# A change to a kernel

A Trainium2 kernel in Tile. Each change is traced through the code before it is run; then its result is given, and at the end why.

## The inputs

From the reference program:

~~~python
D_MODEL = 1024
BATCH = 1
SEQ = 1024
DEPTH = 1
DEC_BATCH = 8
DEC_SEQ = 16
PAST_LEN = 256
CHUNK = 64
EPS = 1e-6
MLA_HEADS = 16
QK_NOPE = 64
QK_ROPE = 32
V_HEAD = 64
Q_LORA = 384
KV_LORA = 256
ROPE_THETA = 10000.0
MLA_SCALE = (QK_NOPE + QK_ROPE) ** -0.5
Q_BLOCK = 128
GM_CHUNK = 128
GM_GROUPS = 8
GM_WIDTH = 1024
GM_GROUP_DIM = GM_WIDTH // GM_GROUPS
N_MEM = 256
MEM_HEADS = 4
MEM_HEAD_DIM = 128
MEM_SCALE = MEM_HEAD_DIM ** -0.5
PEER_HEADS = 8
N_KEYS = 128
N_EXPERTS = N_KEYS * N_KEYS
PEER_TOPK = 16
PEER_QDIM = 256
PEER_HALF = PEER_QDIM // 2
PEER_BLOCK = 128
IN_TOTAL = Q_LORA + KV_LORA + QK_ROPE + 2 * GM_WIDTH + 2 * D_MODEL
kernel_name = 'hybrid_mla_gmlp_peer_stream_step'
~~~

The reference program's inputs, by name, type and shape:

~~~text
x_prompt: float32 [1, 1024, 1024]
x_sample: float32 [8, 16, 1024]
cache_mla_ckv: float32 [1, 8, 256, 256]
cache_mla_krope: float32 [1, 8, 256, 32]
cache_mem_k: float32 [1, 8, 256, 4, 128]
cache_mem_v: float32 [1, 8, 256, 4, 128]
mem_prompt: float32 [1, 256, 1024]
g_mix: float32 [1, 1024]
w_in: float32 [1, 1024, 4768]
g_q_lat: float32 [1, 384]
w_uq: float32 [1, 384, 1536]
g_qn: float32 [1, 64]
g_qr: float32 [1, 32]
g_kv_lat: float32 [1, 256]
g_kr: float32 [1, 32]
w_uk: float32 [1, 256, 1024]
w_uv: float32 [1, 256, 1024]
g_kn: float32 [1, 64]
w_oa: float32 [1, 1024, 1024]
g_gm: float32 [1, 1024]
w_s: float32 [1, 8, 128, 128]
b_s: float32 [1, 8, 128]
w_ob: float32 [1, 1024, 1024]
w_o: float32 [1, 1024, 1024]
g_xattn: float32 [1, 1024]
g_mem: float32 [1, 1024]
w_cq: float32 [1, 1024, 512]
g_cq: float32 [1, 128]
w_ck: float32 [1, 1024, 512]
g_ck: float32 [1, 128]
w_cv: float32 [1, 1024, 512]
w_co: float32 [1, 512, 1024]
g_ffn: float32 [1, 1024]
w_pq: float32 [1, 1024, 2048]
sub_keys: float32 [1, 8, 2, 128, 128]
peer_u: float32 [1, 16384, 1024]
peer_v: float32 [1, 16384, 1024]
~~~

## The kernel

This version passes the check below. Parts that the changes do not touch are left out, as marked.

~~~python
from contextlib import ExitStack
import numpy as np
import concourse.bass as bass
import concourse.bacc as bacc
import concourse.tile as tile
from concourse import mybir
from concourse.bass_utils import run_bass_kernel_spmd
F32 = mybir.dt.float32
F32R = mybir.dt.float32r
BF = mybir.dt.bfloat16
I32 = mybir.dt.int32
U32 = mybir.dt.uint32
# ... lines 13 to 15 left out
PSUM = bass.MemoryType.PSUM
DRAM = bass.MemoryType.DRAM
P = 128
D = 1024
SEQ = 1024
NST, STOK, PAST = 8, 16, 256
NTILE = 9
SAMPLE = 8
H = 16
QLAT, KVLAT, ROPE, NOPE, QKD, VH = 384, 256, 32, 64, 96, 64
MH, MD, NMEM = 4, 128, 256
EPS = 1e-6
MLA_SCALE = float(96 ** -0.5)
MEM_SCALE = float(128 ** -0.5)
NEG = -1e30
PAIRS = [(0, 1, 0, 8), (1, 1, 0, 4), (2, 1, 0, 2), (3, 1, 0, 2), (4, 4, 0, 1),
# ... lines 32 to 38 stand in the diff
LAG = 6
A4 = 12
SB = 2
AB = 4
PLAG = (0, 2, 3)
GATHER = 1400.0
ROUTE = 4000.0
DEFER = 6000.0
RPACE = True
GB = 4
# ... lines 49 to 60 left out
def rope_tables():
    inv = (np.float32(10000.0) ** (-np.arange(16, dtype=np.float32) / np.float32(16))).astype(np.float32)
    pos = np.concatenate([np.arange(SEQ), np.tile(PAST + np.arange(STOK), NST)]).astype(np.float32)
# ... lines 64 to 66 left out
def layout(i):
# ... lines 68 to 72 left out
    past = f['cache_mla_ckv']
    a['past'] = np.concatenate([past.transpose(0, 2, 1).reshape(NST, 2, P, PAST).transpose(0, 2, 1, 3),
                                past.reshape(NST, 2, P, KVLAT).transpose(0, 2, 1, 3)], 2)
    a['kropeT'] = f['cache_mla_krope'].transpose(0, 2, 1)
    a['cmk'] = f['cache_mem_k'].transpose(2, 3, 0, 1)
    a['cmv'] = f['cache_mem_v'].reshape(NST, 2, P, MH, MD).transpose(3, 2, 0, 1, 4).reshape(MH, P, 16, MD)
    w = f['w_in']
    o = np.cumsum([0, QLAT, KVLAT + ROPE, D, D, D, D])
    a['w_cq_lat'] = w[:, o[0]:o[1]].reshape(2, 4, P, QLAT).transpose(0, 2, 1, 3)
    a['w_ckv'] = w[:, o[1]:o[2]].reshape(2, 4, P, KVLAT + ROPE).transpose(0, 2, 1, 3)
# ... lines 83 to 86 left out
    uq = f['w_uq'].reshape(QLAT, H, QKD)
    a['w_uq'] = pack(np.concatenate([uq[:, :, :NOPE].reshape(QLAT, -1), uq[:, :, NOPE:].reshape(QLAT, -1)], 1), 512)
    a['w_uk'] = pack(f['w_uk'], 1024)
    a['w_ukT'] = f['w_uk'].reshape(KVLAT, 2, 8 * NOPE).transpose(1, 2, 0).reshape(2, 8, NOPE, KVLAT).transpose(0, 2, 1, 3)
    a['w_uv'] = pack(f['w_uv'], 1024)
# ... lines 92 to 97 left out
    a['bs_s'] = np.tile(f['b_s'][:, None, :STOK], (1, NST, 1)).reshape(1, 8, P)
# ... lines 99 to 106 left out
    blk = np.where(np.arange(P)[:, None] // STOK == np.arange(P)[None] // STOK, 0.0, NEG).astype(np.float32)
# ... lines 108 to 113 left out
OUTS = {'y': (SEQ + P, D), 'ckv': (SEQ + P, KVLAT), 'kr': (SEQ + P, ROPE), 'mk': (NMEM, MH * MD),
# ... lines 115 to 117 left out
class Net:
    def __init__(self, ctx, tc, A, groups=GROUPS, peer=True, debug=None):
        self.tc, self.nc, self.A = tc, tc.nc, A
        self.groups, self.peer, self.debug = groups, peer, debug
        self.cp = self.pool(ctx, "const", 1)
        self.rt = self.pool(ctx, "experts", 4)
        self.gp = self.pool(ctx, "gather", LAG + 1)
        self.ps = self.pool(ctx, "psum", 2, space=PSUM)
        self.dr = self.pool(ctx, "dram", 1, space=DRAM)
        self.clock = self.gclock = self.rclock = self.tclock = 0.0
        self.busy, self.last = False, None
# ... lines 129 to 134 stand in the diff
        return ctx.enter_context(self.tc.tile_pool(name=name, bufs=bufs, **k))
    def mm(self, out, lhsT, rhs, share=1, **k):
        n = 1
        for d in rhs.shape[1:]:
            n *= d
        self.clock += max(n, 128) * (0.43 if rhs.dtype in (F32R, BF) else 1.69) / share
        i = self.nc.tensor.matmul(out, lhsT, rhs, **k)
        if self.busy:
            self.after(i)
        else:
            self.last = i
            self.pump()
    def after(self, i):
        if self.last is not None and PACE:
# ... lines 149 to 154 left out
    def pump(self):
# ... lines 156 to 162 left out
        while self.sclock <= self.clock:
            t = next(self.scatters, None)
            if t is None:
# ... lines 166 to 168 left out
        while self.gclock <= self.clock:
            t = next(self.stream)
            if t is None:
# ... lines 172 to 175 left out
    def step_route(self):
        t = next(self.routes[0])
        if t is None:
            if not self.tails:
                self.tclock = self.rclock
            self.tails.append(self.routes.pop(0))
        else:
            self.rclock += t
    def step_tail(self):
        try:
            self.tclock += next(self.tails[0]) * self.hurry
# ... lines 187 to 201 left out
    def finish_scatter(self):
        while self.spread < len(self.dense):
            self.busy = True
            t = next(self.scatters, None)
            self.busy = False
            if t is None and (self.routes or self.tails):
                self.force_route()
            elif t is not None:
# ... lines 210 to 212 left out
    def drain(self):
        self.busy = True
        while next(self.stream) is not None:
            pass
        self.busy = False
    def dma(self, out, in_):
        n = 4
        for d in out.shape:
            n *= d
        self.gclock += n / BANDWIDTH
        return self.nc.sync.dma_start(out, in_)
    store = dma
    def mid(self, name, n=1024):
        return self.a4.tile([P, 1024], F32, name=name, tag="a4")[:, :n]
    def spare(self, name):
        return self.sm.tile([P, 3 * TMAX], F32, name=name, tag="cqT", bufs=1)
    def small(self, name, n, tag, bufs):
        return self.sm.tile([P, n], F32, name=name, tag=tag, bufs=bufs)
    def psum(self, tag, name):
        return self.ps.tile([P, 512], F32, name=name, tag=tag, bufs=4 if tag == "mm" else 2)
    def weight(self, key, c):
        src = self.A[key][c]
        k, n = src.shape[1:]
        w = self.wp.tile([P, 2048], F32, name="w", tag="w")
        v = w[:, :k * n].rearrange("p (k n) -> p k n", k=k)
        self.dma(v, src)
        return v
    def rows(self, key, off, n):
# ... lines 241 to 247 stand in the diff
    def rstd(self, ss, m):
        nc = self.nc
        r = self.small("rs", 48, "rstd", 6)[:, :m]
        nc.scalar.activation(r, ss, AF.Sqrt, bias=self.eps)
        nc.vector.reciprocal(r, r)
        return r
    def mmN(self, out, xT, i, w, k0=0, start=True, stop=True):
        K = w.shape[1]
        for k in range(K):
            self.mm(out, xT[:, k0 + k, i * P:(i + 1) * P], w[:, k, :],
# ... lines 258 to 262 left out
    def transposes(self, src, parts, dst, scale=None):
        for c in range(0, len(src), 4):
            m = min(4, len(src) - c)
            pt = self.psum("tr", "pt")
            for k in range(m):
                self.tr(pt[:parts, k * P:k * P + P], src[c + k])
            o, s = dst[:, c:c + m, :], pt[:parts, :m * P].rearrange("p (k t) -> p k t", k=m)
            self.copy(o, s) if scale is None else self.copy(o, s, scale=scale)
    def flip(self, x, n):
# ... lines 272 to 274 left out
    def squares(self, ss, x):
        junk = self.mid("junk")
        self.nc.scalar.activation(junk, x, AF.Square, scale=1.0 / 32, accum_out=ss)
    def normT(self, xs, ss, gain, dst, spill=None):
        nc, n = self.nc, len(xs)
        r = self.rstd(ss[:, :n], n)
        for i, x in enumerate(xs):
            xn = self.mid("xn")
            self.copy(xn, x, scale=r[:, i:i + 1])
            if spill:
                spill(i, xn)
            for c in range(2):
                pt = self.psum("tr", "pt")
                for k in range(4):
                    self.tr(pt[:, k * P:k * P + P], xn[:, (4 * c + k) * P:(4 * c + k + 1) * P])
# ... lines 290 to 297 stand in the diff
        nc = self.nc
        cg, sg = self.rope[:, which, t, :], self.rope[:, which + 1, t, :]
        tmp = self.small("rtmp", 256, "rtmp", 1)[:, :heads * ROPE].rearrange("p (h r) -> p h r", h=heads)
        nc.vector.tensor_tensor(tmp[:, :, :16], xn[:, :, 16:], bc(sg[:, None, :16], [P, heads, 16]), op=ALU.mult)
        nc.vector.tensor_tensor(tmp[:, :, 16:], xn[:, :, :16], bc(sg[:, None, 16:], [P, heads, 16]), op=ALU.mult)
        nc.vector.tensor_tensor(out, xn, bc(cg[:, None, :], [P, heads, ROPE]), op=ALU.mult)
        nc.vector.tensor_tensor(out, out, tmp, op=ALU.add)
    def setup(self):
        nc, A, cp = self.nc, self.A, self.cp
# ... lines 307 to 310 left out
        self.eps = cp.tile([P, 1], F32, name="eps")
        nc.vector.memset(self.eps, EPS)
# ... lines 313 to 323 left out
        self.dma(gqk[:NOPE], A['gqk'])
        self.gq = cp.tile([P, 1], F32, name="gq")
        nc.vector.memset(self.gq[NOPE:QKD], MLA_SCALE)
        nc.vector.tensor_tensor(self.gq[:NOPE], gqk[:NOPE, 0:1], gqk[:NOPE, 1:2], op=ALU.mult)
        nc.vector.tensor_scalar(self.gq[:NOPE], self.gq[:NOPE], MLA_SCALE, None, op0=ALU.mult)
# ... lines 329 to 332 left out
        self.kd, self.vd = dt("kd", [QKD, H, NTILE, P]), dt("vd", [P, NTILE, D])
        self.own_c, self.own_r = dt("own_c", [P, KVLAT]), dt("own_r", [P, H])
        self.own_t, self.own_k = dt("own_t", [P, 2, P]), dt("own_k", [ROPE, P])
        self.qd = dt("qd", [QKD, H, NTILE, P])
# ... lines 337 to 341 left out
    def rope_tables(self, tiles):
        n = len(tiles)
        raw = self.mid("rope", 2 * n * ROPE).rearrange("p (a t r) -> p a t r", a=2, t=n)
        for i, t in enumerate(tiles):
            self.dma(raw[:, :, i], self.A['rope'][:, :, t])
        self.rope = self.small("rope", 4 * 3 * ROPE, "rope", 1)[:, :4 * n * ROPE].rearrange("p (a t r) -> p a t r", a=4, t=n)
        for k in range(4):
            self.nc.vector.tensor_tensor(self.rope[:, k], raw[:, k % 2],
                                         bc(self.g_rope[:, None, 32 * k:32 * k + 32], [P, n, ROPE]), op=ALU.mult)
    def kv_mm(self, ckvT, i, kr, vd, wk, wv):
        nc = self.nc
        ss = self.small("ssk", 16, "ssq", 6)
        kas = []
        for c in range(2):
            pk = self.psum("mm", "pk")
            self.mmN(pk, ckvT, i, wk[:, :, c * 512:(c + 1) * 512])
            p3 = pk.rearrange("p (h d) -> p h d", h=8)
            ka = self.mid("ka", 8 * QKD).rearrange("p (h d) -> p h d", h=8)
            self.copy(ka[:, :, :NOPE], p3)
            self.head_squares(ss[:, 8 * c:8 * c + 8], p3, 8, NOPE)
            nc.vector.tensor_copy(ka[:, :, NOPE:], bc(kr[:, None, :], [P, 8, ROPE]))
            kas.append(ka)
        vs = self.mid("vs")
        for c in range(2):
            pv = self.psum("mm", "pv")
            self.mmN(pv, ckvT, i, wv[:, :, c * 512:(c + 1) * 512])
            self.copy(vs[:, c * 512:(c + 1) * 512], pv)
        self.store(vd, vs)
        r = self.rstd(ss, 16)
        for c in range(2):
            nc.vector.tensor_tensor(kas[c][:, :, :NOPE], kas[c][:, :, :NOPE],
                                    bc(r[:, 8 * c:8 * c + 8, None], [P, 8, NOPE]), op=ALU.mult)
        return kas
    def heads_out(self, xas, dst, scale=None):
        for c, xa in enumerate(xas):
# ... lines 377 to 406 stand in the diff
        xs = []
        for i in range(2):
            x = self.mid("memx")
            self.dma(x, A['mem'][i * P:(i + 1) * P])
            self.squares(ss[:, i:i + 1], x)
            xs.append(x)
        mT = self.act_slot("mT", 256)
        self.normT(xs, ss, self.gc['mem'], mT)
        mkT = self.mid("mkT").rearrange("p (h t) -> p h t", h=MH)
# ... lines 416 to 418 left out
        wk = [self.weight('w_ck', c) for c in range(2)]
        for i in range(2):
            pk = self.psum("mm", "pmk")
            for c in range(2):
                self.mmN(pk[:, c * 256:(c + 1) * 256], mT, i, wk[c])
            ks = self.mid("mks", 512)
            self.copy(ks, pk)
            k3 = ks.rearrange("p (h d) -> p h d", h=MH)
            s2 = self.small("ssm", 16, "ssq", 6)[:, :MH]
            self.head_squares(s2, k3, MH, MD)
# ... lines 429 to 433 left out
        wv = [self.weight('w_cv', c) for c in range(2)]
        for i in range(2):
            pv = self.psum("mm", "pmv")
            for c in range(2):
                self.mmN(pv[:, c * 256:(c + 1) * 256], mT, i, wv[c])
            self.copy(mv[:, i], pv)
# ... lines 440 to 442 left out
    def inputs(self, tiles):
        ss = self.small("ssx", 4, "ss8", 4)
        xs = []
        for i, t in enumerate(tiles):
            x = self.mid("x")
            self.dma(x, self.A['x'][t * P:(t + 1) * P])
            self.squares(ss[:, i:i + 1], x)
            xs.append(x)
        return xs, ss
    def head(self, tiles, xs, ss):
        hT = self.act_slot("hT", P * len(tiles))
        self.normT(xs, ss, self.gc['mix'], hT)
        return hT
    def latents(self, tiles, hT):
        nc, n = self.nc, len(tiles)
        ss = self.small("ssl", 12, "ssl", 2)
        lat = [self.mid("lat", QLAT + KVLAT + ROPE) for _ in tiles]
        for key, o, m, parts in (('w_ckv', 384, 288, ((1, 0, 256), (2, 256, 32))), ('w_cq_lat', 0, 384, ((0, 0, 384),))):
            w = [self.weight(key, c) for c in range(2)]
            for i in range(n):
                pl = self.psum("mm", "pl")
                for c in range(2):
                    self.mmN(pl[:, :m], hT, i, w[c], 4 * c, start=c == 0, stop=c == 1)
                for k, p0, d in parts:
                    dst, src = lat[i][:, o + p0:o + p0 + d], pl[:, p0:p0 + d]
                    nc.scalar.activation(dst, src, AF.Square, scale=float(d) ** -0.5,
                                         accum_out=ss[:, 3 * i + k:3 * i + k + 1])
                    nc.vector.tensor_copy(dst, src)
        return lat, self.rstd(ss[:, :3 * n], 3 * n)
    def projections(self, tiles, hT, lat, r):
        nc, A = self.nc, self.A
        n, T = len(tiles), P * len(tiles)
        vgs = self.act_slot("vg", T)
        vg = [vgs.rearrange("p k t -> p (k t)")[:, i * D:(i + 1) * D] for i in range(n)]
        def zv(c):
            w = self.weight('w_zv', c)
            for i in range(n):
                pz = self.psum("mm", "pz")
                self.mmN(pz[:, :256], hT, i, w)
# ... lines 482 to 484 left out
        cqT = self.spare("cqT")[:, :3 * T].rearrange("p (k t) -> p k t", k=3)
        ckT = self.mid("ckT", 2 * T).rearrange("p (k t) -> p k t", k=2)
        krs = self.small("krs", 4 * ROPE, "krs", 2).rearrange("p (c r) -> p c r", c=4)
        for i, t in enumerate(tiles):
            l = lat[i]
            cq, ck, kr = l[:, :384], l[:, 384:640], l[:, 640:672]
# ... lines 491 to 496 left out
        for i, t in enumerate(tiles):
            l = lat[i]
            cq, ck, kr = l[:, :384], l[:, 384:640], l[:, 640:672]
            nc.vector.scalar_tensor_tensor(ck, ck, r[:, 3 * i + 1:3 * i + 2], self.g_kv, op0=ALU.mult, op1=ALU.mult)
            self.store(A['ckv'][t * P:(t + 1) * P], ck)
            if t == SAMPLE:
                self.store(self.own_c, ck)
            self.transposes([ck[:, k * P:(k + 1) * P] for k in range(2)], P, ckT[:, :, i * P:(i + 1) * P])
            nc.vector.tensor_scalar(kr, kr, r[:, 3 * i + 2:3 * i + 3], None, op0=ALU.mult)
            self.rotate(krs[:, i:i + 1, :], kr[:, None, :], i, 2, 1)
            self.store(A['kr'][t * P:(t + 1) * P], krs[:, i, :])
        def q_mm(i, t):
            qas = [self.mid("qa", 8 * QKD).rearrange("p (h d) -> p h d", h=8) for _ in range(2)]
            s2 = self.small("ssq", 32, "ssq2", 4)
            for c in range(3):
                pq = self.psum("mm", "pq")
                self.mmN(pq, cqT, i, wu[c])
                if c < 2:
                    p3 = pq.rearrange("p (h d) -> p h d", h=8)
                    self.copy(qas[c][:, :, :NOPE], p3)
                    self.head_squares(s2[:, 8 * c:8 * c + 8], p3, 8, NOPE)
                else:
                    p3 = pq.rearrange("p (h d) -> p h d", h=H)
                    for e in range(2):
                        self.copy(qas[e][:, :, NOPE:], p3[:, 8 * e:8 * e + 8])
                    self.head_squares(s2[:, 16:], p3, H, ROPE)
            rq = self.rstd(s2, 32)
            for c in range(2):
                qn, qr = qas[c][:, :, :NOPE], qas[c][:, :, NOPE:]
                nc.vector.tensor_tensor(qn, qn, bc(rq[:, 8 * c:8 * c + 8, None], [P, 8, NOPE]), op=ALU.mult)
                xr = self.small("xr", 256, "xr", 1).rearrange("p (h r) -> p h r", h=8)
                nc.vector.tensor_tensor(xr, qr, bc(rq[:, 16 + 8 * c:24 + 8 * c, None], [P, 8, ROPE]), op=ALU.mult)
                self.rotate(qr, xr, i, 0, 8)
            return qas
        wu = [self.weight('w_uq', c) for c in range(3)]
        qas = [q_mm(i, t) for i, t in enumerate(tiles)]
        wk, wv = self.weight('w_uk', 0), self.weight('w_uv', 0)
        kas = []
        for i, t in enumerate(tiles):
            if t == SAMPLE:
                so = self.small("so", H, "ssq", 6)
                co = ckT[:, :, i * P:(i + 1) * P]
                self.key_squares(so, co, wk)
                self.store(self.own_r, self.rstd(so, H))
                self.store(self.own_t, co)
                pt = self.psum("tr", "pt")
                self.tr(pt[:ROPE, :P], krs[:, i, :])
                kt = self.small("krT", 256, "sk", 2)[:ROPE, :P]
                self.copy(kt, pt[:ROPE, :P])
                self.store(self.own_k, kt)
                kas.append(None)
            else:
                kas.append(self.kv_mm(ckT, i, krs[:, i, :], self.vd[:, t], wk, wv))
# ... lines 550 to 554 left out
        ss = self.small("ssv", 4, "ss8", 4)
        for i in range(n):
            self.squares(ss[:, i:i + 1], vg[i])
        r = self.rstd(ss[:, :n], n)
        for i in range(n):
            nc.vector.tensor_scalar(vg[i], vg[i], r[:, i:i + 1], None, op0=ALU.mult)
        m = len([t for t in tiles if t != SAMPLE])
# ... lines 562 to 568 left out
        for c in range(4):
            w = self.weight('w_zu', c)
            for b in range(2):
                pz = self.psum("mm", "pz")
                self.mmT(pz[:, :T], hT, w, b)
                nc.scalar.activation(uT[:, 2 * c + b, :], pz[:, :T], AF.Gelu)
        if SAMPLE in tiles:
            i = tiles.index(SAMPLE)
# ... lines 577 to 584 left out
            for b in range(NST):
                self.dma(trs[b * STOK:(b + 1) * STOK, :, b * STOK:(b + 1) * STOK], A['wsT'][:STOK, :, :STOK])
# ... lines 587 to 589 left out
        bT = self.act_slot("bT", T)
        for g in range(8):
            pm = self.psum("mm", "pmix")
            for i, t in enumerate(tiles):
                self.mm(pm[:, i * P:(i + 1) * P], vg[i][:, g * P:(g + 1) * P],
                        trs[:, g, :] if t == SAMPLE else trp[:, g, :], start=True, stop=True)
            mx = self.small("mx", TMAX, "row", 2)
# ... lines 597 to 601 left out
            if SAMPLE in tiles:
# ... lines 603 to 605 left out
            if g % 2 == 0:
                wg = self.weight('w_gb', g // 2)
            pg = self.psum("mm", "pg")
            self.mmT(pg[:, :T], hT, wg, g % 2)
            nc.scalar.activation(bT[:, g, :], pg[:, :T], AF.Sigmoid)
        for c in range(4):
            wo = self.weight('w_ob', c)
            for b in range(2):
                po = self.psum("mm", "po")
                self.mmT(po[:, :T], uT, wo, b)
                nc.vector.tensor_tensor(bT[:, 2 * c + b, :], po[:, :T], bT[:, 2 * c + b, :], op=ALU.mult)
        return bT
    def gate(self, tiles, hT, sa):
        nc, T = self.nc, P * len(tiles)
        for c in range(4):
            w = self.weight('w_ga', c)
            for b in range(2):
                pg = self.psum("mm", "pg")
                for k in range(8):
                    self.mm(pg[:, :T], w[:, k, b * P:(b + 1) * P], hT[:, k, :], start=k == 0, stop=k == 7)
                    if k < 7:
                        yield
                nc.scalar.activation(sa[:, 2 * c + b, :], pg[:, :T], AF.Sigmoid)
                yield
    def softmax(self, chunks, name, pr=None):
        nc = self.nc
        m = self.small("smx", 8, "smx", 8)
        k = len(chunks)
        if pr is None:
# ... lines 635 to 640 left out
        for c, s in enumerate(chunks):
            w = s.shape[-1]
            nc.scalar.activation(pr[:, o:o + w], s, AF.Exp, bias=m[:, 0:1], accum_out=m[:, 4 + c:5 + c])
# ... lines 644 to 646 left out
        nc.vector.reciprocal(m[:, 6:7], m[:, 4:5])
        self.copy(pr[:, :o], pr[:, :o], scale=m[:, 6:7])
        return pr
    def pipeline(self, units, stages, lags):
        for s in range(len(units) + max(lags)):
            for f, l in zip(stages, lags):
                if 0 <= s - l < len(units):
                    f(units[s - l])
    def attend_prompt(self, tiles, oT, gate):
        nc = self.nc
        ts = [t for t in tiles if t != SAMPLE]
# ... lines 658 to 661 left out
        st, ld = {}, {}
        def load(l):
            hs = 2 * w * l
            qt = self.mid("qts").rearrange("p (h t k) -> p h t k", h=2 * w, k=P)
            self.dma(qt[:QKD, :, :n], self.qd[:, hs:hs + 2 * w, ts[0]:nk])
            kt = []
            for h in range(2):
                k = self.mid("kts").rearrange("p (h t k) -> p h t k", h=w, k=P)
                self.dma(k[:QKD, :, :nk], self.kd[:, hs + w * h:hs + w * (h + 1), :nk])
                kt += [k[:, e] for e in range(w)]
            vt = self.mid("vts").rearrange("p (t v) -> p t v", v=P * w)
            self.dma(vt[:, :nk], self.vd[:, :nk, l * w * P:(l + 1) * w * P])
            ld[l] = qt, kt, vt
        def scores(u):
            hp, i, h = u
            l, o = hp // w, hp % w
            if l not in ld:
                load(l)
            if 2 * (n * o + i) + h == n * w and l + 1 < H // 2 // w:
                load(l + 1)
# ... lines 682 to 685 left out
            for c in range(0, t + 1, 4):
# ... lines 687 to 692 left out
                chunks.append(s[:, :m * P])
            st[u] = self.softmax(chunks, "pr")
        def flip(u):
            st[u] = self.flip(st[u], ts[u[1]] + 1)
        def values(u):
            hp, i, h = u
            if not h:
                return
            vt, t = ld[hp // w][2][:, :, hp % w * P:], ts[i]
            po = self.psum('tr', "pov")
            for k in range(t + 1):
                for e in range(2):
                    self.mm(po[64 * e:64 * e + 64, :P], vt[:, k, 64 * e:64 * e + 64], st[hp, i, e][:, k, :], 2,
# ... lines 706 to 712 stand in the diff
        fill.due = 0.0
        units = [(hp, i, h) for hp in range(H // 2) for i in range(n) for h in range(2)]
        self.pipeline(units, (fill, scores, flip, values), (0,) + PLAG)
    def masked_q(self, qT, parts):
        s = qT.rearrange("p (g two t) -> p two g t", two=2, t=STOK)
        d = self.qm[:parts].rearrange("p b (g two t) -> p b two g t", two=2, t=STOK)
        for b in range(2):
            self.nc.vector.tensor_copy(d[:, b, b], s[:, b])
    def stream_scores(self, s, k, parts):
        for b in range(2):
# ... lines 723 to 739 stand in the diff
            wk = self.wp.tile([P, 2048], F32, name="wkT", tag="w").rearrange("p (h d) -> p h d", h=8)
# ... lines 741 to 747 stand in the diff
            qa = [self.mid("qa").rearrange("p (b h t) -> p b h t", b=NST, h=8) for _ in range(2)]
            for k in range(2):
                for g in range(2):
                    ps = self.psum("mm", "pqa")
                    for e in range(4):
                        h = 4 * g + e
                        self.mm(ps[:, e * P:(e + 1) * P], wk[NOPE:, h, k * P:(k + 1) * P], qq[NOPE:, h, :],
# ... lines 755 to 768 stand in the diff
                for c in range(3):
                    for k in range(2):
                        l = pa[:, k, c * P:(c + 1) * P] if c < 2 else ok[:, k, b * STOK:(b + 1) * STOK]
                        self.mm(s3[:l.shape[1], c], l, qa[k][:, b].rearrange("p h t -> p (h t)"),
                                start=k == 0, stop=k == 1)
                v = lambda x: x.rearrange("p c (h t) -> p c h t", h=8)
                nc.vector.tensor_tensor(v(tm[:, :2]), v(s3[:, :2]),
                                        bc(rp[:, 2 * b:2 * b + 2, hs, None], [P, 2, 8, STOK]), op=ALU.mult)
                nc.vector.tensor_tensor(v(tm[:STOK, 2:]), v(s3[:STOK, 2:]),
                                        bc(ro[:, b:b + 1, hs, None], [STOK, 1, 8, STOK]), op=ALU.mult)
                st[b] = pa, kr, u, tm
            def scores(b):
                pa, kr, u, tm = st[b]
                s = self.psum("s", "s")[:, :PAST + STOK]
                self.mm(s, qr[:, b].rearrange("p h t -> p (h t)"), kr, start=True, stop=False)
                for c in range(2):
                    self.mm(s[:, c * P:(c + 1) * P], tm[:, c], self.ident, start=False, stop=False)
                self.mm(s[:, PAST:], tm[:STOK, 2], self.ident[:STOK, :STOK], start=False, stop=True)
                self.softmax([s], "pr", u[:, 3 * P:])
            def flip(b):
                pa, kr, u, tm = st[b]
                pr = u[:, 3 * P:]
                pt = self.psum("tr", "pt")
                for c in range(3):
                    w = min(P, PAST + STOK - c * P)
                    self.tr(pt[:w, c * P:c * P + P], pr[:, c * P:c * P + w])
                self.copy(u[:, :2 * P], pt[:, :2 * P])
                self.copy(u[:STOK, 2 * P:3 * P], pt[:STOK, 2 * P:3 * P])
            def values(b):
                pa, kr, u, tm = st[b]
# ... lines 799 to 808 stand in the diff
                    h = 2 * hp + e
                    for m in range(2):
                        o = 64 * (8 * half + h)
                        self.mm(po[64 * e:64 * e + 64, :P], wv[:, m, o:o + 64],
                                ol[m][:, h].rearrange("p b t -> p (b t)"), 2, start=m == 0, stop=m == 1,
                                tile_position=(0, 64 * e))
                self.copy(oT[:, 4 * half + hp, i * P:(i + 1) * P], po[:, :P])
    def merge(self, tiles, oT, bT, sa, after):
        nc, A = self.nc, self.A
        n, T = len(tiles), P * len(tiles)
        ahead = self.inputs(after) if after else None
        for c in range(4):
            w = self.weight('w_oa', c)
            for b in range(2):
                k = 2 * c + b
                po = self.psum("mm", "po")
                self.mmT(po[:, :T], oT, w, b)
                nc.vector.tensor_tensor(sa[:, k, :], sa[:, k, :], po[:, :T], op=ALU.mult)
                nc.vector.tensor_tensor(bT[:, k, :], bT[:, k, :], sa[:, k, :], op=ALU.add)
        hT = self.head(after, *ahead) if after else None
        xs = []
        for t in tiles:
            x = self.mid("x1")
            self.dma(x, A['x'][t * P:(t + 1) * P])
            xs.append(x)
        part = self.small("part", 4 * TMAX // P, "part", 2).rearrange("p (i c) -> p i c", c=4)
        for c in range(4):
            w = self.weight('w_o', c)
            for i in range(n):
                po = self.psum("mm", "po")
                self.mmN(po[:, :256], bT, i, w)
                self.residual(xs[i], po, c, 256, part[:, i, c:c + 1])
        return xs, self.total(part, n), hT
    def residual(self, x, po, c, w, ss):
        xc = x[:, c * w:(c + 1) * w]
        self.nc.vector.tensor_tensor(xc, po[:, :w], xc, op=ALU.add)
        junk = self.small("junk", 256, "xr", 1).bitcast(BF)[:, :w]
        self.nc.scalar.activation(junk, xc, AF.Square, scale=1.0 / 32, accum_out=ss)
    def total(self, part, n):
        ss = self.small("ssx", 4, "ss8", 4)
        self.nc.vector.reduce_sum(ss[:, :n], part[:, :n], axis=AX.X)
        return ss
    def cross(self, tiles, xs, ss):
        nc, A = self.nc, self.A
        n, T = len(tiles), P * len(tiles)
        h2T = self.act_slot("h2T", T)
        self.normT(xs, ss, self.gc['xattn'], h2T)
        wq = [self.weight('w_cq', c) for c in range(2)]
        if tiles[0] != SAMPLE:
# ... lines 858 to 861 left out
        oT = self.act_slot("coT", T, MH)
        qn, st, ld = {}, {}, {}
        if SAMPLE in tiles:
            self.qm = self.spare("qm")[:, :2 * P].rearrange("p (b t) -> p b t", b=2)
            nc.vector.memset(self.qm, 0.0)
        def load(h):
            k = self.act.tile([P, 8 * TMAX], F32, name="cks", tag="act")[:, :2048].rearrange("p (b k) -> p b k", b=NST)
            self.dma(k, A['cmk'][h])
            v = self.wp.tile([P, 2048], F32, name="cvs", tag="w").rearrange("p (b c v) -> p b c v", b=NST, c=2)
            self.dma(v, A['cmv'][h].rearrange("p (b c) v -> p b c v", b=NST))
            ld[h] = k, v
        for i in range(n):
# ... lines 874 to 877 left out
            self.copy(q, pq)
            q3 = q.rearrange("p (h d) -> p h d", h=MH)
            s2 = self.small("ssc", 16, "ssq", 6)[:, :MH]
            self.head_squares(s2, q3, MH, MD)
# ... lines 882 to 888 left out
        def scores(u):
# ... lines 890 to 893 left out
            if tiles[i] == SAMPLE:
                if h == 0:
                    load(0)
                if h + 1 < MH:
                    load(h + 1)
# ... lines 899 to 902 left out
            st[u] = self.mid("pr")
            self.softmax([s[:, :256]], "pr", st[u])
        def flip(u):
            i, h = u
            if tiles[i] != SAMPLE:
                st[u] = self.flip(st[u], 2)
                return
            pr, st[u] = st[u], st[u][:, 512:].rearrange("p (c b t) -> p c b t", c=2, b=2)
            nc.vector.memset(st[u], 0.0)
# ... lines 912 to 914 left out
            s5 = pt[:, :256].rearrange("p (c g two t) -> p c two g t", c=2, two=2, t=STOK)
            d5 = st[u].rearrange("p c b (g two t) -> p c b two g t", two=2, t=STOK)
            for b in range(2):
                self.copy(d5[:, :, b, b], s5[:, :, b])
        def values(u):
            i, h = u
            po = self.psum("mm", "pco")[:, :P]
            if tiles[i] == SAMPLE:
                for b in range(2):
                    for c in range(2):
                        for g in range(4):
                            self.mm(po[32 * g:32 * g + 32], st[u][:, c, b, 32 * g:32 * g + 32], ld[h][1][:, 2 * g + b, c],
# ... lines 927 to 929 left out
                self.copy(ld['o'][:, h * MD:(h + 1) * MD], po)
                if h == MH - 1:
                    self.transposes([ld['o'][:, e * MD:(e + 1) * MD] for e in range(MH)], P,
                                    oT[:, :, i * P:(i + 1) * P])
            else:
                for c in range(2):
                    self.mm(po, mv[:, c, h * MD:(h + 1) * MD], st[u][:, c, :], start=c == 0, stop=c == 1)
                self.copy(oT[:, h, i * P:(i + 1) * P], po)
        self.pipeline([(i, h) for i in range(n) for h in range(MH)], (scores, flip, values), (0, 2, 3))
        part = self.small("part", 4 * TMAX // P, "part", 2).rearrange("p (i c) -> p i c", c=4)
        for c in range(2):
            w = self.weight('w_co', c)
            for i in range(n):
                po = self.psum("mm", "pc")
                self.mmN(po, oT, i, w)
                self.residual(xs[i], po, c, 512, part[:, i, c:c + 1])
        return self.total(part[:, :, :2], n)
    def top16(self, v, ix, s, w):
        nc = self.nc
        s2 = self.rp.tile([P, P], F32, name="s2", tag="s2", bufs=3)[:, :w]
# ... lines 950 to 956 left out
    def pre_route(self, tiles, xs, ss):
        nc, A = self.nc, self.A
        T = P * len(tiles)
# ... lines 960 to 969 left out
        self.normT(xs, ss, self.gc['ffn'], h3T, spill)
        return h3T
    def route(self, tiles, h3T):
        nc, A = self.nc, self.A
        n, T = len(tiles), P * len(tiles)
        sv = [self.rp.tile([P, 16, 16], F32, name="sv", tag="sv", bufs=3) for _ in tiles]
        si = [self.rp.tile([P, 16, 16], U32, name="si", tag="si", bufs=3) for _ in tiles]
        for h in range(8):
            w = self.weight('w_pq', h)
            sk = self.small("sk", 256, "sk", 2).rearrange("p (b k) -> p b k", b=2)
            self.dma(sk, A['skT'][:, 2 * h:2 * h + 2, :])
            q2 = self.mid("qp", 2 * T).rearrange("p (b t) -> p b t", b=2)
            for b in range(2):
                pq = self.psum("s", "ppq")
                self.mmT(pq[:, :T], h3T, w, b)
                self.copy(q2[:, b, :], pq[:, :T])
            for i in range(n):
# ... lines 987 to 989 left out
                sc = self.small("sc", 256, "sc", 2).rearrange("p (b k) -> p b k", b=2)
                self.copy(sc, s[:, :256].rearrange("p (b k) -> p b k", b=2))
# ... lines 992 to 1099 left out
    def weights(self, t, e, g, dots):
        w = self.rt.tile([P, P], F32, name="wk", tag="wk", bufs=1)
        self.nc.scalar.activation(w, dots, AF.Gelu)
        self.nc.vector.tensor_tensor(w, w, g, op=ALU.mult)
        self.outs.append((t, e, w))
    def outer(self, t, e, w):
# ... lines 1106 to 1116 left out
        for k in range(P):
            self.late.append((add, k, self.gather(self.A['peer_v'], e[:, k:k + 1], "v")))
# ... lines 1119 to 1121 left out
        self.late.append((finish, x2))
        yield
    def gathers(self):
        self.outs, self.done = [], None
        u = v = None
        while True:
            m = 0
            if self.done and v is None and not self.outs:
                self.late.append((self.weights, *self.done))
                self.done = None
            if u is None and self.ready and not self.done:
                u = self.inner(self.ready.pop(0))
            if u is not None:
                try:
                    next(u)
# ... lines 1137 to 1140 left out
            if v is None and self.outs:
                v = self.outer(*self.outs.pop(0))
            if v is not None:
                try:
                    next(v)
# ... lines 1146 to 1151 left out
            elif u is None and v is None and not self.ready and not self.outs and not self.done:
# ... lines 1153 to 1156 left out
    def settle(self, lag=None):
        while len(self.late) > (LAG if lag is None else lag):
            f, *a = self.late.pop(0)
            f(*a)
    def scatter(self):
        nc, sp = self.nc, self.sp
        self.gd = {t: self.dr.tile([P, P, P], F32, name=f"gd{t}") for t in self.dense}
        for t in self.dense:
            while t not in self.picks:
                yield None
            pk = sp.tile([P, 5, P], BF, name="pk", tag="pk", bufs=1)
            self.dma(pk, self.pb[t])
            def build(t0):
                a = sp.tile([P, 3, P, SB], BF, name="sa", tag="sa", bufs=2)
# ... lines 1171 to 1173 left out
                for e, x in enumerate((o, b)):
                    nc.vector.tensor_tensor(x, self.iotas, bc(pk[:, e, None, c], [P, P, SB]), op=ALU.is_equal)
                nc.vector.tensor_tensor(a, bc(o[:, None], [P, 3, P, SB]), bc(pk[:, 2:, None, c], [P, 3, P, SB]), op=ALU.mult)
# ... lines 1177 to 1179 left out
            for t0 in range(0, P, SB):
# ... lines 1181 to 1187 left out
                st = sp.tile([P, SB, P], F32, name="stage", tag="stage", bufs=4)
                self.copy(st, pg[:, :SB * P].rearrange("p (e j) -> p e j", e=SB))
                self.store(self.gd[t][t0:t0 + SB].rearrange("t i j -> i t j"), st)
                yield SCATTER * self.hurry * SB / 4
            self.spread += 1
    def split(self, hi, lo, raw):
        self.copy(hi, raw)
        self.nc.vector.tensor_tensor(lo, raw, hi.bitcast(F32), op=ALU.subtract)
    def dense_layer(self, ctx):
        nc, A = self.nc, self.A
        tiles = self.dense
        n = len(tiles)
        T = n * P
# ... lines 1201 to 1204 left out
        for i, t in enumerate(tiles):
            x = dp.tile([P, D], F32, name="dx", tag="u", bufs=3)
            self.dma(x, self.h3d[t])
            for c in range(2):
# ... lines 1209 to 1213 left out
                self.copy(a, p3)
# ... lines 1215 to 1217 left out
            ys.append(y)
        held = {}
        def inner(s):
            ph = dp.tile([P, SUPER, T], F32R, name="ph", tag="ph", bufs=2)
            pl = dp.tile([P, SUPER, T], F32R, name="pl", tag="pl", bufs=2)
            for e in range(SUPER):
                blk = s * SUPER + e
                if e % GB == 0:
                    gs = [dp.tile([P, GB, P], F32, name="dg", tag="dg", bufs=2 * n) for _ in tiles]
# ... lines 1227 to 1245 left out
                self.copy(ph[:, e, :], a)
                nc.vector.tensor_tensor(pl[:, e, :], a, ph[:, e, :].bitcast(F32), op=ALU.subtract)
            held[s] = ph, pl
        def outer(s):
            ph, pl = held.pop(s)
            for half in range(2):
                po = [self.psum("s" if i < 2 else "tr", f"pd{i}") for i in range(n)]
                for e in range(SUPER):
                    blk = s * SUPER + e
                    v = dp.tile([P, 512], F32, name="v", tag="v", bufs=4)
                    self.dma(v, A['peer_v'][blk * P:(blk + 1) * P, half * 512:(half + 1) * 512])
# ... lines 1257 to 1264 left out
                for i in range(n):
                    y = ys[i][:, half * 512:(half + 1) * 512]
# ... lines 1267 to 1270 left out
                inner(s + 1)
            outer(s)
        for i, t in enumerate(tiles):
            self.store(A['y'][t * P:(t + 1) * P], ys[i])
    def mixer(self, ctx):
        self.act = self.pool(ctx, "act", AB)
        self.wp = self.pool(ctx, "w", 3)
        self.a4 = self.pool(ctx, "a4", A4)
        self.sm = self.pool(ctx, "small", 2)
# ... lines 1280 to 1289 stand in the diff
            T = P * len(tiles)
            bT = self.projections(tiles, hT, *lat)
            sa = self.act_slot("sa", T)
            gate = self.gate(tiles, hT, sa)
# ... lines 1294 to 1304 stand in the diff
            ss = self.cross(tiles, xs, ss)
            if after:
                lat = self.latents(after, hT)
            self.finish_routes()
            h3T = self.pre_route(tiles, xs, ss)
            self.rclock = self.clock
            parts = [tiles]
            if not after:
                self.hurry = HURRY
                parts = [[t for t in tiles if t in self.dense], [t for t in tiles if t not in self.dense]]
            for p in filter(None, parts):
                i = tiles.index(p[0])
                self.routes.append(self.route(p, h3T[:, :, i * P:(i + len(p)) * P]))
# ... lines 1318 to 1320 left out
    def run(self):
        self.dense = DENSE if self.peer else ()
        self.picks = []
        with ExitStack() as part:
            self.rp = self.rt
# ... lines 1326 to 1334 left out
def kernel(**inputs):
    a = layout(inputs)
    nc = bacc.Bacc("TRN2", target_bir_lowering=False, num_devices=1)
    A = {n: nc.dram_tensor(n, v.shape, F32, kind="ExternalInput").ap() for n, v in a.items()}
    for n, s in OUTS.items():
        A[n] = nc.dram_tensor(n, s, F32, kind="ExternalOutput").ap()
# ... lines 1341 to 1344 left out
    y, ckv, kr = o['y'], o['ckv'], o['kr']
    return (y[:SEQ].reshape(1, SEQ, D), y[SEQ:].reshape(NST, STOK, D),
            ckv[:SEQ].reshape(1, 1, SEQ, KVLAT), kr[:SEQ].reshape(1, 1, SEQ, ROPE),
            o['mk'].reshape(1, 1, NMEM, MH, MD), o['mv'].reshape(1, 1, NMEM, MH, MD),
            ckv[SEQ:].reshape(1, NST, STOK, KVLAT), kr[SEQ:].reshape(1, NST, STOK, ROPE),
            o['vg'].reshape(1, NST, STOK, D))
~~~

## The check

Each version is built for the chip and then run in the instruction-level simulator with its race detector on. The run must end, and the outputs must be finite and agree with the reference within bounds. A version can fail by a data race, a semaphore race, a deadlock, NaN or inf, wrong values, a read of memory that it has not written, or a refusal by the build. The simulator fills memory that was never written with NaN and refuses most reads of bytes that still belong to an earlier tile. Tile gives a tile its slot at its first write; tiles of one tag take their slots in the order in which the code first writes them, while other ready work may be reordered; a deadlock over slots is found when the kernel is built.

## Change 1, to the kernel above

~~~diff
--- before.py
+++ after.py
@@ -32,7 +32,7 @@
          (0, 1, 8, 8), (1, 1, 4, 4), (2, 1, 2, 3), (3, 1, 2, 2), (4, 1, 1, 2), (5, 3, 1, 1), (8, 8, 0, 1)]
 NCAND = sum(n * m for _, n, _, m in PAIRS)
 NBEST = sum(n * m for _, n, _, m in PAIRS[:5])
-DENSE = (2, 3, 4, 5)
+DENSE = (1, 2, 3, 4)
 SUPER = 4
 GROUPS = [(0, 8), (1, 2), (3, 4, 5), (6, 7)]
 TMAX = 3 * P
@@ -129,6 +129,7 @@
         self.routes, self.tails, self.ready, self.late = [], [], [], []
         self.stream = self.gathers()
         self.open = self.spread = 0
+        self.full = {}
         self.hurry = 1.0
         self.sclock, self.scatters = 0.0, self.scatter()
     def pool(self, ctx, name, bufs, **k):
@@ -241,7 +242,7 @@
         ap = self.A[key]
         return bass.AP(tensor=ap.tensor, offset=ap.offset + off, ap=[[0, P], [1, n]])
     def act_slot(self, name, T, k=8):
-        t = self.act.tile([P, 8 * TMAX], F32, name=name, tag="act")
+        t = self.full[name] = self.act.tile([P, 8 * TMAX], F32, name=name, tag="act")
         return t[:, :k * T].rearrange("p (k t) -> p k t", k=k)
     def copy(self, out, in_, **k):
         self.nc.scalar.activation(out, in_, AF.Copy, **k)
@@ -290,8 +291,8 @@
                 nc.vector.tensor_tensor(dst[:, 4 * c:4 * c + 4, i * P:(i + 1) * P],
                                         pt.rearrange("p (k t) -> p k t", k=4),
                                         bc(gain[:, 4 * c:4 * c + 4, None], [P, 4, P]), op=ALU.mult)
-    def head_squares(self, ss, src, heads, d):
-        sq = self.mid("sq", heads * d).rearrange("p (h d) -> p h d", h=heads)
+    def head_squares(self, ss, src, heads, d, sq=None):
+        sq = (self.mid("sq", heads * d) if sq is None else sq).rearrange("p (h d) -> p h d", h=heads)
         self.nc.scalar.activation(sq, src, AF.Square, scale=float(d) ** -0.5)
         self.nc.vector.reduce_sum(ss, sq, axis=AX.X)
     def rotate(self, out, xn, t, which, heads):
@@ -377,30 +378,13 @@
             xt = self.mid("xt").rearrange("p (h t) -> p h t", h=8)
             self.transposes([xa[:, h, :] for h in range(8)], QKD, xt[:QKD], scale=scale)
             self.store(dst[:, 8 * c:8 * c + 8], xt[:QKD])
-    def key_squares(self, ss, ckT, wk):
+    def key_squares(self, ss, ckT, wk, room=None):
         for c in range(2):
             pk = self.psum("mm", "pk")
             for k in range(2):
                 self.mm(pk, ckT[:, k, :], wk[:, k, c * 512:(c + 1) * 512], start=k == 0, stop=k == 1)
-            self.head_squares(ss[:, 8 * c:8 * c + 8], pk.rearrange("p (h d) -> p h d", h=8), 8, NOPE)
-    def past_norms(self):
-        self.own = self.mid("own")
-        self.rpast = self.own[:, :16 * H].rearrange("p (c h) -> p c h", c=16)
-        wk = self.weight('w_uk', 0)
-        def load(b):
-            ck = self.mid("ckp", 512).rearrange("p (k t) -> p k t", k=2)
-            self.dma(ck, self.A['past'][b, :, :2])
-            return ck
-        cks = [load(0)]
-        for b in range(NST):
-            if b + 1 < NST:
-                cks.append(load(b + 1))
-            ck = cks[b]
-            for i in range(2):
-                self.key_squares(self.rpast[:, 2 * b + i], ck[:, :, i * P:(i + 1) * P], wk)
-        r = self.rpast
-        self.nc.scalar.activation(r, r, AF.Sqrt, bias=self.eps)
-        self.nc.vector.reciprocal(r, r)
+            self.head_squares(ss[:, 8 * c:8 * c + 8], pk.rearrange("p (h d) -> p h d", h=8), 8, NOPE,
+                              None if room is None else room[:, 512 * c:512 * c + 512])
     def memory(self):
         nc, A = self.nc, self.A
         ss = self.small("ssx", 4, "ss8", 4)
@@ -706,7 +690,7 @@
                             start=k == 0, stop=k == t, tile_position=(0, 64 * e))
             self.copy(oT[:, hp, i * P:(i + 1) * P], po[:, :P])
         def fill(u):
-            fill.due += 64 / len(units)
+            fill.due += (32 if SAMPLE in tiles else 64) / len(units)
             while fill.due >= 1:
                 next(gate, None)
                 fill.due -= 1
@@ -723,17 +707,24 @@
             for g in range(4):
                 self.mm(s[32 * g:32 * g + 32, :], self.qm[:parts, b, 32 * g:32 * g + 32], k(2 * g + b), 4,
                         start=b == 0, stop=b == 1, tile_position=(0, 32 * g))
-    def attend_sample(self, tiles, oT):
-        nc, A, rp = self.nc, self.A, self.rpast
-        i = tiles.index(SAMPLE)
-        oc = self.wp.tile([P, 2048], F32, name="oc", tag="w")[:STOK].rearrange("p (b d) -> p b d", b=NST)
-        self.dma(oc, self.own_c.rearrange("(b t) d -> t b d", b=NST))
-        ro = self.own[:STOK, 5 * P:6 * P].rearrange("p (b h) -> p b h", b=NST)
+    def attend_sample(self, tiles, oT, gate):
+        nc, A = self.nc, self.A
+        i, T = tiles.index(SAMPLE), P * len(tiles)
+        room = [self.full[n][:, 8 * T:8 * T + 1024] for n in ('oT', 'sa', 'bT', 'hT')]
+        own = self.spare("own")
+        rp = own[:, :16 * H].rearrange("p (c h) -> p c h", c=16)
+        oc = []
+        for k in range(2):
+            o = room[k][:STOK].rearrange("p (b d) -> p b d", b=4)
+            self.dma(o, self.own_c[64 * k:64 * k + 64].rearrange("(b t) d -> t b d", b=4))
+            oc += [o[:, b] for b in range(4)]
+        ro = own[:STOK, 5 * P:6 * P].rearrange("p (b h) -> p b h", b=NST)
         self.dma(ro, self.own_r.rearrange("(b t) h -> t b h", b=NST))
-        ok = self.own[:, 2 * P:5 * P].rearrange("p (k t) -> p k t", k=3)
+        ok = own[:, 2 * P:5 * P].rearrange("p (k t) -> p k t", k=3)
         self.dma(ok[:, :2], self.own_t)
         self.dma(ok[:ROPE, 2], self.own_k)
-        wv = self.weight('w_uv', 0)
+        wn = self.weight('w_uk', 0)
+        wv = None
         st = {}
         for half in range(2):
             hs = slice(8 * half, 8 * half + 8)
@@ -741,7 +732,7 @@
             self.dma(wk[NOPE:], A['w_ukT'][half])
             qq = self.mid("qq").rearrange("p (h t) -> p h t", h=8)
             self.dma(qq[NOPE:], self.qd[:NOPE, hs, SAMPLE])
-            qi, qr = wk[:ROPE, :4].rearrange("p h d -> p (h d)"), wk[:ROPE, 4:].rearrange("p h d -> p (h d)")
+            qi, qr = self.mid("qi")[:ROPE], qq[:ROPE].rearrange("p h t -> p (h t)")
             self.dma(qi.rearrange("p (h t) -> p h t", h=8), self.qd[NOPE:, hs, SAMPLE])
             qr = qr.rearrange("p (b h t) -> p b h t", b=NST, h=8)
             nc.vector.tensor_copy(qr.rearrange("p b h t -> p h b t"), qi.rearrange("p (h b t) -> p h b t", h=8, b=NST))
@@ -755,14 +746,25 @@
                                 start=True, stop=True)
                     for e in range(4):
                         self.copy(qa[k][:, :, 4 * g + e, :], ps[:, e * P:(e + 1) * P].rearrange("p (b t) -> p b t", b=NST))
-            ol = [self.mid("ol").rearrange("p (h b t) -> p h b t", h=8, b=NST) for _ in range(2)]
+            ol = [r.rearrange("p (h b t) -> p h b t", h=8, b=NST) for r in room[2:]]
+            def fetch(b):
+                pa, u = self.mid("past").rearrange("p (a t) -> p a t", a=4), self.mid("unit")
+                self.dma(pa, A['past'][b])
+                if not half:
+                    for k in range(2):
+                        self.key_squares(rp[:, 2 * b + k], pa[:, :2, k * P:(k + 1) * P], wn, u)
+                    r = rp[:, 2 * b:2 * b + 2]
+                    nc.scalar.activation(r, r, AF.Sqrt, bias=self.eps)
+                    nc.vector.reciprocal(r, r)
+                st[b] = pa, u
             def keys(b):
-                pa = self.mid("past").rearrange("p (a t) -> p a t", a=4)
-                self.dma(pa, A['past'][b])
+                pa, u = st[b]
+                if half:
+                    for _ in range(4):
+                        next(gate, None)
                 kr = self.small("kr", TMAX, "row", 2)[:ROPE, :PAST + STOK]
                 self.dma(kr[:, :PAST], A['kropeT'][b])
                 self.copy(kr[:, PAST:], ok[:ROPE, 2, b * STOK:(b + 1) * STOK])
-                u = self.mid("unit")
                 tm = u[:, :3 * P].rearrange("p (c t) -> p c t", c=3)
                 s = self.psum("s", "sn")
                 s3 = s[:, :3 * P].rearrange("p (c t) -> p c t", c=3)
@@ -799,10 +801,11 @@
                 po = self.psum("mm", "pol")
                 for m in range(2):
                     for c in range(3):
-                        l, r = (pa[:, 2 + c], tm[:, c]) if c < 2 else (oc[:, b], tm[:STOK, c])
+                        l, r = (pa[:, 2 + c], tm[:, c]) if c < 2 else (oc[b], tm[:STOK, c])
                         self.mm(po[:, m * P:(m + 1) * P], l[:, m * P:(m + 1) * P], r, start=c == 0, stop=c == 2)
                     self.copy(ol[m][:, :, b, :], po[:, m * P:(m + 1) * P].rearrange("p (h t) -> p h t", h=8))
-            self.pipeline(list(range(NST)), (values, flip, scores, keys), (3, 2, 1, 0))
+            self.pipeline(list(range(NST)), (values, flip, scores, keys, fetch), (4, 3, 2, 1, 0))
+            wv = wv or self.weight('w_uv', 0)
             for hp in range(4):
                 po = self.psum("tr", "pov")
                 for e in range(2):
@@ -1280,10 +1283,7 @@
         self.sp = self.pool(ctx, "scatter", 2)
         self.setup()
         groups = [list(g) for g in self.groups]
-        first = self.inputs(groups[0])
-        if SAMPLE in groups[0]:
-            self.past_norms()
-        hT = self.head(groups[0], *first)
+        hT = self.head(groups[0], *self.inputs(groups[0]))
         lat = self.latents(groups[0], hT)
         for gi, tiles in enumerate(groups):
             after = groups[gi + 1] if gi + 1 < len(groups) else None
@@ -1294,11 +1294,9 @@
             if gi == 0:
                 self.memory()
             oT = self.act_slot("oT", T)
-            if SAMPLE in tiles and gi:
-                self.past_norms()
             self.attend_prompt(tiles, oT, gate)
             if SAMPLE in tiles:
-                self.attend_sample(tiles, oT)
+                self.attend_sample(tiles, oT, gate)
             for _ in gate:
                 pass
             xs, ss, hT = self.merge(tiles, oT, bT, sa, after)
~~~

### Trace

1. Hunks in order.
- `DENSE` moves from (2,3,4,5) to (1,2,3,4): tile choice for `scatter` and `dense_layer`.
- `self.full` and `act_slot` keep the whole [P, 8*TMAX] "act" tile by name.
- `head_squares` and `key_squares` accept a caller's scratch. `past_norms` is removed, with its "a4" tiles `own` and `ckp` and its "w" tile.
- `fill` spends 32 gate steps in the sample group, not 64.
- `attend_sample`: `room` is the tail of four act tiles, `own` moves to tag "cqT" (bufs 1), `oc` moves to `room[0:2]`, `wn` is a new "w" tile, `wv` is loaded later.
- `qi` becomes an "a4" tile; `qr` moves into `qq[:ROPE]`.
- `ol` moves to `room[2:]`; a new stage `fetch`; `keys` steps `gate`.
- `values` reads `oc[b]`; the pipeline has five stages; `wv` is loaded after it.
- `mixer` drops both `past_norms` calls and passes `gate`.

2. Does `room` stay in bounds and off live data? The sample group is (0, 8), T = 256, so `8 * T:8 * T + 1024` is columns 2048 to 3071 of 3072. The slots `oT`, `sa`, `bT`, `hT` use `:k * T` = 0 to 2047, so the ranges are disjoint. SAMPLE lies in group 0, so `full['hT']` is the hT of this group. The four tiles are already live together under AB = 4: `hT` for `gate`, `bT` and `sa` until `merge`, `oT` from `attend_prompt`. `mT` was released at the end of `memory`, before `oT`. `hT` now lives until the last `ol[1]` read, and the next act tile (`head(after)`) is written in `merge`, after that.

3. `oc`. `room[k][:16]` is viewed as b = 4, d = 256; the source `own_c[64k:64k+64]` is 4 streams × 16 tokens × 256. List index 4k + b names stream 4k + b. `oc[b]` is [16, 256], sliced `l[:, m*P:(m+1)*P]`, base partition 0, like `tm[:STOK, c]`. The DMA fills all 1024 columns on the 16 partitions read.

4. `own`. `spare` gives 1152 columns; `rp` takes 0 to 255, `ok` 256 to 639, `ro` 640 to 767. The single "cqT" slot was held by `cqT`, last read in `q_mm`, earlier in program order. The next user, `qm` in `cross`, is written after `attend_sample` ends. Lines 416 to 418 and 440 to 442 of `memory` are left out; the printed lines take no `spare` there.

5. Who writes `rp` before `keys` reads it? `fetch(b)` runs at step b, `keys(b)` at step b + 1. In half 0, `key_squares(rp[:, 2*b+k], ...)` writes 16 heads as `ss[:, 8c:8c+8]` for both k, then Sqrt and reciprocal run once on `rp[:, 2b:2b+2]`. For b = 0 rows 0, 1; for b = 7 rows 14, 15. Half 1 skips this by `if not half`, so nothing is normalised twice. `pa[:, :2, k*P:(k+1)*P]` equals the old `past[b, :, :2]` slice. The scratch `u[:, 512c:512c+512]` is written by ScalarE from PSUM and reduced by VectorE; the later writes to `tm` and `pr` in the same tile are tracked overwrites. The scratch left over in `u` is not read: `tm[:STOK, 2]` and `pr[:272]` are written before use.

6. `qq` and `qr`. The DMA writes `qq[NOPE:]`, partitions 64 to 127; `tensor_copy` writes partitions 0 to 31 from `qi`, 1024 columns each side. The two uses share no partition. `scores` reads `qr[:, b]` at base 0 with `kr` at base 0.

7. Does "a4" (12 slots) overflow? Held through a half: `qq`, `qa[0]`, `qa[1]` = 3; `qi` frees after its copy. At step s, `values(s-4)` is issued before `fetch(s)`, so units s-3 to s are live: 8 tiles. Total 11. `memory` makes `mkT` and `mv` (the creation of `mv` is left out), and `cross` has `if tiles[0] != SAMPLE:` with lines 858 to 861 left out, where these could be reloaded. The old code held `own`, `qq` briefly, two `qa`, two `ol` and units s-2 to s (6): 11 as well, since `qq` was free after the `qa` matmuls. The new peak matches a count known to fit beside whatever those hidden lines hold. `gate` takes no "a4" tile. At the change of half, all units and `qa` are released before `qq`, `qi` and `qa` are written again.

8. Does "w" (3 slots) deadlock? The gate yields 8 times per (c, b): 64 steps, 16 per weight. `fill` has n = 1, 16 units, 2 steps each: 32 steps. Step 32 stops at the `yield` after the sigmoid of c = 1, b = 1; the weight for c = 1 has no more reads and `pg` is evacuated, so nothing is held through half 0.
- Half 0: `wn` (live to `fetch(7)`), `wk` (free after the `qa` matmuls), then `wv`: at most 2 to 3 live.
- Half 1: `wv` held, `wk` frees after `qa`, gate weights for c = 2 (keys 0 to 3) and c = 3 (keys 4 to 7): `wn` is already free, so at most 3.
`wv = wv or ...` first sees `None`; in half 1 it tests the truth of an access pattern, and the Trainium skill does not say how that object answers. A length by its first dim of 128 or the default both give true.

9. PSUM "mm" (4 bufs) while the gate runs. `keys(b)` takes 4 steps: b = 0 issues k = 0 to 3 with `start=k == 0`, b = 1 issues k = 4 to 7 and the sigmoid (next 8 passes k = 7 and reaches the final yield). `pg` stays open across one step, during which `values` takes one `pol`; in half 1 `fetch` takes no PSUM. The Trainium skill, PSUM — Partial Sum Buffer, states that a first matmul clears written-bits only in its own bank; `pol`, `sn` and `pt` are separate live tiles in other banks, so the open sum survives. 8 × 4 = 32 completes the 64 steps; the closing `for _ in gate` finds nothing. The gate writes `sa[:, 4..7]` and reads `hT[:, k]`, below column 2048.

10. `ol`. Each `ol[m][:, :, b, :]` is written for b = 0 to 7 before the `hp` loop reads it; half 1 rewrites after those tracked reads. As matmul moving operand it is fp32 SBUF at base 0, 128 columns.

11. `DENSE`. Tiles 1, 2 are group 1, tiles 3, 4 part of group 2; the count stays 4. Tile 5 becomes a gathered tile in a mixed group that is not last, as tile 1 was with tile 2 before. `parts` in the last group has an empty dense list, dropped by `filter(None, parts)`. The lines of `route` that split dense tiles (among 992 to 1099) are left out.

12. No pool grows. No fault follows from the printed lines. The riskiest new access is `fetch` holding four units in "a4", closed by the stage order `(values, flip, scores, keys, fetch), (4, 3, 2, 1, 0)`, which caps the count at 11 of 12. The residual risk is a slot deadlock from hidden holders or from the new `DENSE` pacing. The forecast is a pass.

Verdict before the run: it passes the check (chance of passing: 77 in 100).

### Result

The version passed the check. It also gave the right result on a Trainium2 chip.

## Why change 1 passed

A near version failed with a data race:

~~~text
PsumBankConflict: PSUM bank conflict (core 0): PE WRITE(s_1574) and the earlier PE WRITE(s_1574) both use PSUM bank 7, partitions 0-31, and nothing orders them: the earlier instruction is PE instruction #616 and engine PE is only synchronized with PE instructions through #607. PSUM collision: two Tensor Engine matmuls from different row tiles (stationary operands at SBUF partitions 64 and 0, tiling mode 32x128) write the same PSUM bank quadrant (partitions 0-127 and 0-127) without ordering. The PE array runs different row tiles of one tiling mode concurrently; on trn2 this is NRT error 1004 (PSUM_COLLISION) at 4 or more fp32 columns per matmul and silently wrong sums at 1-2 columns.
[cut]
~~~

From that version to this one:

~~~diff
--- before.py
+++ after.py
@@ -723,5 +723,5 @@
         ok = own[:, 2 * P:5 * P].rearrange("p (k t) -> p k t", k=3)
         self.dma(ok[:, :2], self.own_t)
-        self.dma(ok[64:64 + ROPE, 2], self.own_k)
+        self.dma(ok[:ROPE, 2], self.own_k)
         wn = self.weight('w_uk', 0)
         wv = None
@@ -733,5 +733,5 @@
             qq = self.mid("qq").rearrange("p (h t) -> p h t", h=8)
             self.dma(qq[NOPE:], self.qd[:NOPE, hs, SAMPLE])
-            qi, qr = room[1][64:64 + ROPE], room[0][64:64 + ROPE]
+            qi, qr = self.mid("qi")[:ROPE], qq[:ROPE].rearrange("p h t -> p (h t)")
             self.dma(qi.rearrange("p (h t) -> p h t", h=8), self.qd[NOPE:, hs, SAMPLE])
             qr = qr.rearrange("p (b h t) -> p b h t", b=NST, h=8)
@@ -763,7 +763,7 @@
                     for _ in range(4):
                         next(gate, None)
-                kr = self.small("kr", TMAX, "row", 2)[64:64 + ROPE, :PAST + STOK]
+                kr = self.small("kr", TMAX, "row", 2)[:ROPE, :PAST + STOK]
                 self.dma(kr[:, :PAST], A['kropeT'][b])
-                self.copy(kr[:, PAST:], ok[64:64 + ROPE, 2, b * STOK:(b + 1) * STOK])
+                self.copy(kr[:, PAST:], ok[:ROPE, 2, b * STOK:(b + 1) * STOK])
                 tm = u[:, :3 * P].rearrange("p (c t) -> p c t", c=3)
                 s = self.psum("s", "sn")
~~~

The easiest place to break is `scores`, where four matmuls build one PSUM tile `s`. The first has `qr[:, b]` as stationary operand over 32 partitions. The last has `tm[:STOK, 2]` over 16 partitions from partition 0. Both write all 128 output partitions of one bank.

The rule comes from the message, and the Trainium skill, PSUM — Partial Sum Buffer, agrees with it: writes from different row tiles of one tiling mode into one bank and quadrant need ordering by software, or they raise error 1004 (at 1 or 2 fp32 columns, the sums are silently wrong instead).

The near version placed `qr` at `room[0][64:64 + ROPE]` and `kr` at `[64:64 + ROPE, :PAST + STOK]`. The message names `s_1574`, stationary operands at partitions 64 and 0, and mode 32x128. The pair is likely these two matmuls: the earlier is PE instruction #616, and PE was synchronized only through #607.

The lines of `scores` are the same in the passing version. What protects them is `qq[:ROPE]` for `qr` and `[:ROPE, :PAST + STOK]` for `kr`. Both short matmuls then use the row tile at partition 0, so no two row tiles of that mode share the bank. This version was right on the chip; no chip run of the near version is shown.

The trace in hindsight. The forecast reached the pass without the deciding rule. Step 6 holds the deciding fact, "`qr[:, b]` at base 0 with `kr` at base 0", but never sets it against `tm[:STOK, 2]` in the same bank. For matmul writes to PSUM, step 9 checks only written-bits, and step 12 ranks "a4" as riskiest.

Steps 4, 7 and 11 rested on left-out lines: `memory`, the hidden holders in `cross`, and the dense split in `route`. Step 8 guessed how `wv or` evaluates an access pattern. The build and run settle these: no slot deadlock with 11 of 12 "a4" tiles counted, none in "w", and right values under the new `DENSE`.

To carry over. When a change moves a stationary operand of 64 or fewer partitions to another tile or start partition, list every matmul that writes the same PSUM tile. Check that those of one tiling mode share a row tile, or are ordered, or write different banks or quadrants.
